# A change to a kernel

A Trainium2 kernel in raw Bass. Each change is traced through the code before it is run; then its result is given, and at the end why.

## The inputs

From the reference program:

~~~python
D_MODEL = 1024
BATCH = 1
SEQ = 128
DEPTH = 2
DEC_BATCH = 1
DEC_SEQ = 1024
PAST_LEN = 128
GRID_W = 64
N_MIXERS = 2
N_DIFF_LAYERS = (DEPTH + 1) // 2
N_GQA_LAYERS = DEPTH // 2
DIFF_HEADS = 8
DIFF_HEAD_DIM = 64
DIFF_WIDTH = DIFF_HEADS * 2 * DIFF_HEAD_DIM
GQA_HEADS = 16
GQA_KV_HEADS = 4
GQA_GROUP = GQA_HEADS // GQA_KV_HEADS
GQA_HEAD_DIM = 64
GQA_Q_WIDTH = GQA_HEADS * GQA_HEAD_DIM
GQA_KV_WIDTH = GQA_KV_HEADS * GQA_HEAD_DIM
ROPE_DIM = 64
ROPE_THETA = 10000.0
D_FF = 2816
CONV_WIDTH = 3
Q_BLOCK = 128
NORM_EPS = 1e-6
N_MOD = 6
kernel_name = "hybrid_diffattn_gqa_convffn_dit_step"
_drawn_inputs = setup_inputs
def setup_inputs(seed: int = 0) -> dict:
    key = jax.random.key(seed)
    ks = jax.random.split(key, 25)
    nrm = lambda k, shape: jax.random.normal(k, shape, jnp.float32)
    dh2 = 2 * DIFF_HEAD_DIM
    return {
        "x_prompt": nrm(ks[0], (BATCH, SEQ, D_MODEL)),
        "x_sample": nrm(ks[1], (DEC_BATCH, DEC_SEQ, D_MODEL)),
        "cache_k_diff": nrm(ks[2], (DEC_BATCH, N_DIFF_LAYERS, DIFF_HEADS, PAST_LEN, dh2)),
        "cache_v_diff": nrm(ks[3], (DEC_BATCH, N_DIFF_LAYERS, DIFF_HEADS, PAST_LEN, dh2)),
        "cache_k_gqa": nrm(ks[4], (DEC_BATCH, N_GQA_LAYERS, GQA_KV_HEADS, PAST_LEN, GQA_HEAD_DIM)),
        "cache_v_gqa": nrm(ks[5], (DEC_BATCH, N_GQA_LAYERS, GQA_KV_HEADS, PAST_LEN, GQA_HEAD_DIM)),
        "c": nrm(ks[6], (DEC_BATCH, D_MODEL)),
        "c_ctx": nrm(ks[7], (D_MODEL,)),
        "mod_w": nrm(ks[8], (DEPTH, D_MODEL, N_MOD * D_MODEL)) * D_MODEL ** -0.5,
        "mod_b": nrm(ks[9], (DEPTH, N_MOD * D_MODEL)) * 0.02,
        "norm_attn": 1.0 + 0.05 * nrm(ks[10], (DEPTH, D_MODEL)),
        "norm_ffn": 1.0 + 0.05 * nrm(ks[11], (DEPTH, D_MODEL)),
        "w_qkv_diff": nrm(ks[12], (N_DIFF_LAYERS, D_MODEL, 3 * DIFF_WIDTH)) * D_MODEL ** -0.5,
        "w_o_diff": nrm(ks[13], (N_DIFF_LAYERS, DIFF_WIDTH, D_MODEL)) * DIFF_WIDTH ** -0.5,
        "lambda_diff": 0.1 * nrm(ks[14], (N_DIFF_LAYERS, 4, DIFF_HEAD_DIM)),
        "subln_diff": 1.0 + 0.05 * nrm(ks[15], (N_DIFF_LAYERS, dh2)),
        "w_qkv_gqa": nrm(ks[16], (N_GQA_LAYERS, D_MODEL, GQA_Q_WIDTH + 2 * GQA_KV_WIDTH)) * D_MODEL ** -0.5,
        "w_o_gqa": nrm(ks[17], (N_GQA_LAYERS, GQA_Q_WIDTH, D_MODEL)) * GQA_Q_WIDTH ** -0.5,
        "q_norm_gqa": 1.0 + 0.05 * nrm(ks[18], (N_GQA_LAYERS, GQA_HEAD_DIM)),
        "k_norm_gqa": 1.0 + 0.05 * nrm(ks[19], (N_GQA_LAYERS, GQA_HEAD_DIM)),
        "w_up": nrm(ks[20], (DEPTH, D_MODEL, 2 * D_FF)) * D_MODEL ** -0.5,
        "conv_w": nrm(ks[21], (DEPTH, CONV_WIDTH, 2 * D_FF)) * CONV_WIDTH ** -0.5,
        "conv_b": nrm(ks[22], (DEPTH, 2 * D_FF)) * 0.02,
        "w_down": nrm(ks[23], (DEPTH, D_FF, D_MODEL)) * D_FF ** -0.5,
        "final_norm": 1.0 + 0.05 * nrm(ks[24], (D_MODEL,)),
    }
def setup_inputs(seed=0):
    import zlib
    import numpy as np
    out = dict(_drawn_inputs(seed))
    spreads = {}
    factors = {'cache_k_gqa': 5.487, 'cache_v_gqa': 5.064, 'q_norm_gqa': 8.0, 'conv_b': 3.801}
    for name, (base, spread) in spreads.items():
        noise = np.random.default_rng([zlib.crc32(name.encode()), seed]).standard_normal(out[name].shape)
        drawn = base * np.exp(spread * noise) if base else spread * noise
        out[name] = __import__('jax').numpy.asarray(drawn.astype(out[name].dtype))
    for name, factor in factors.items():
        out[name] = (out[name] * factor).astype(out[name].dtype)
    return out
~~~

## The kernel

This version passes the check below. Parts that the changes do not touch are left out, as marked.

~~~python
from collections import namedtuple
from contextlib import ExitStack
import numpy as np
import concourse.bass as bass
from concourse import mybir
F32 = mybir.dt.float32
F32R = mybir.dt.float32r
ALU = mybir.AluOpType
ACT = mybir.ActivationFunctionType
AX = mybir.AxisListType
P = 128
D = 1024
KC = D // P
NS = 1024
NP = 128
T = NS + NP
TT = T // P
NB = 384
NN = T // NB
PAST = 128
# ... lines 21 to 54 left out
            place, turns = "AB"[turns % 2], turns + 1
            self.place[use], self.prior[use] = place, count.get(place, 0)
            count[place] = count.get(place, 0) + 1
    def bank(self, use):
        return {"A": WORK, "B": WORK + 1}[self.place[use]]
    def done(self, use):
        return self.order[use] + 1
    def wait_free(self, eng, free, use):
        if self.prior[use]:
            eng.wait_ge(free[self.place[use]], self.prior[use])
    def wait_read(self, eng, free, use):
        eng.wait_ge(free[self.place[use]], self.prior[use] + 1)
class Chain:
    def __init__(self, eng, sem, value=0):
        self.eng, self.sem, self.value = eng, sem, value
    def __call__(self, ins):
        ins.then_inc(self.sem, 1)
        self.value = self.value + 1
        self.eng.wait_ge(self.sem, self.value)
def chunks(ap):
    return ap.rearrange("(k p) n -> p k n", p=P)
class Shared:
    pass
def build(nc, a):
    ctx = ExitStack()
    g = Shared()
    g.nc, g.a, g.stack = nc, a, ctx
    with ctx:
        sb = lambda n, s, d=F32: ctx.enter_context(nc.sbuf_tensor(n, s, d))
        g.PS = ctx.enter_context(nc.psum_tensor("psum", [P, 8, 512], F32))
        g.ident = sb("ident", [P, P])
        g.ones_d = sb("ones_d", [P, 1])
        g.ones_v = sb("ones_v", [P, 1])
        g.ones_h = sb("ones_h", [P, 2])
        g.half = sb("half", [P, 4])
        g.par = sb("par", [P, PC_END])
        g.mod = sb("mod", [P, 2 * NMOD, 2])
        g.sc = sb("sc", [P, KC, 32])
        g.coef = sb("coef", [P, 4, KC, 2])
        g.lam = sb("lam", [P, 4])
        with nc.sbuf_tensor("raw_h", [P, KC, T], F32) as g.raw_h, nc.sbuf_tensor("raw_l", [P, KC, T], F32) as g.raw_l:
            pass
        g.Hh = sb("Hh", [P, KC, T], F32R)
        g.Hl = sb("Hl", [P, KC, T], F32R)
        g.x_save = nc.dram_tensor("x_save", [P, KC, T], F32, kind="Internal").ap()
        g.wr = sb("wr", [P, 2, KC, P])
        g.wh = sb("wh", [P, 2, KC, P], F32R)
        g.wl = sb("wl", [P, 2, KC, P], F32R)
        g.one = sb("one", [P, 1])
        g.y_out = [ctx.enter_context(nc.semaphore(f"y_out{i}")) for i in range(2)]
        g.oh_save = nc.dram_tensor("oh_save", [HEADS, P, T], F32, kind="Internal").ap()
        g.act_save = nc.dram_tensor("act_save", [FC, P, T], F32, kind="Internal").ap()
        g.ol_save = nc.dram_tensor("ol_save", [HEADS, P, T], F32, kind="Internal").ap()
        with ExitStack() as s:
            g.x = s.enter_context(nc.sbuf_tensor("x_a", [P, KC, T], F32))
            phase_input(g)
        for layer in range(2):
            with ExitStack() as s:
                (phase_diff_attention, phase_gqa_attention)[layer](g)
            with ExitStack() as s:
                with nc.sbuf_tensor(f"tf_{layer}", [P, 3, 2, 4, NB], F32R) as tf:
                    g.tf = tf
                g.x = s.enter_context(nc.sbuf_tensor(f"x_{layer}", [P, KC, T], F32))
                with nc.sbuf_tensor(f"rest_{layer}", [P, 2 * 4 * NB], F32) as rest:
                    g.rest = rest
                phase_trunk(g, layer)
PC_C, PC_CTX, PC_NA, PC_NF, PC_FIN, PC_SUB, PC_QN, PC_KN = 0, 8, 16, 32, 48, 56, 57, 58
PC_MB = P
PC_CW = 2 * P
PC_CB = PC_CW + 2 * 3 * 2 * FC
PC_END = PC_CB + 2 * 2 * FC
def scope(g, name, sbufs, sems, shared=None, reused=False):
    s = ExitStack()
    held = {n: s.enter_context(g.nc.sbuf_tensor(f"{name}_{n}", shape, dt)) for n, (shape, dt) in sbufs.items()}
    for n in sems.split():
        if reused:
            held[n] = g.nc.alloc_semaphore(name=f"{name}_{n}")
        elif shared is None:
            held[n] = s.enter_context(g.nc.semaphore(f"{name}_{n}"))
        else:
            if n not in shared:
                shared[n] = g.stack.enter_context(g.nc.semaphore(n))
            held[n] = shared[n]
    if reused:
        s.callback(g.nc.all_engine_barrier)
        s.callback(g.nc.clear_and_free_semaphores, [held[n] for n in sems.split()])
    return namedtuple("Phase", held)(**held), s
def product(pe, out, w_hi, w_lo, m_hi, m_lo, start, stop):
    pe.matmul(out, w_hi, m_hi, start=start, stop=False)
    pe.matmul(out, w_lo, m_hi, start=False, stop=False)
    return pe.matmul(out, w_hi, m_lo, start=False, stop=stop)
def linear_bank(g, pe, bank, wh, wl, n, half=None):
    ks = range(KC) if half is None else range(half * KC // 2, (half + 1) * KC // 2)
    for k in ks:
        last = product(pe, g.PS[:, bank, 0:NB], wh[:, k, :], wl[:, k, :], g.Hh[:, k, n * NB:(n + 1) * NB],
                       g.Hl[:, k, n * NB:(n + 1) * NB], k == ks[0], k == ks[-1])
    return last
def normed_banks(g, pe, norm, n, units, ks=range(KC)):
    for k in ks:
# ... lines 154 to 158 left out
def load_out_weights(g, eng, layer, m, sem, dst=None):
    if dst is None:
        dst = g.wr[:, m % 2, :, :]
    if layer == 0:
        eng.dma_start(dst, chunks(g.a.w_o_diff[0])[:, :, m * P:(m + 1) * P]).then_inc(sem, 16)
        return
    rows = g.a.w_o_gqa[0].rearrange("(p u i d) n -> u d p i n", p=2, u=2, i=4)
    for u in range(2):
        for p in range(2):
            eng.dma_start(dst[u * DH:(u + 1) * DH, 4 * p:4 * p + 4, :],
# ... lines 169 to 199 left out
def store_output(g, pool, b, h, p, last, y, start):
# ... lines 201 to 206 left out
    else:
        hi, lo = b.yh[:, 0:n * P], b.yl[:, 0:n * P]
        pool.wait_ge(b.y_out, 16 * pieces + 16)
# ... lines 210 to 212 left out
    if not last:
        pool.wait_ge(b.y_split, pieces + start + 2)
        for save, part in ((g.oh_save, hi), (g.ol_save, lo)):
            pool.dma_start(save[bass.ds(h, 1), :, cols].rearrange("o p t -> (o p) t"), part.bitcast(F32)).then_inc(b.y_out, 16)
# ... lines 217 to 236 left out
class Norm:
    def __init__(self, g, b, index, which, order, stat_banks, full=None):
        self.g, self.b, self.index, self.which, self.order = g, b, index, which, order
# ... lines 240 to 248 left out
    def square(self, act, e):
        m, n = self.order[e]
        c = self.q0 + e
        if m:
            if sums_before(self.order, e) >= 2:
                act.wait_ge(self.b.acc_d, self.a0 + sums_before(self.order, e) - 1)
            dst = self.sq[:, sums_before(self.order, e) % 2, :]
        else:
            dst = self.acc[:, n, :]
        act.activation(dst, self.g.x[:, m, n * NB:(n + 1) * NB], ACT.Square).then_inc(self.b.sq_d, 1)
# ... lines 259 to 336 left out
def phase_input(g):
    nc, a, PS = g.nc, g.a, g.PS
    b, stack = scope(g, "in", {
        "rows": ([P, 5, P], F32), "xn": ([P, 3, D], F32), "sq": ([P, D], F32), "ss": ([P, TT], F32),
# ... lines 341 to 350 left out
    with stack, nc.Block() as block:
        @block.sync
        def _(sp):
# ... lines 354 to 370 left out
            for dst, src in loads:
                sp.dma_start(dst, src).then_inc(b.rows_in, 16)
# ... lines 373 to 383 left out
            sp.wait_ge(b.x_e, 2 * TT)
# ... lines 385 to 387 left out
        def _(act):
# ... lines 389 to 404 left out
            for t in range(6, TT):
# ... lines 406 to 413 left out
        def _(pool):
# ... lines 415 to 419 left out
            pool.memset(g.ones_d[:, :], 1.0 / D).then_inc(b.const, 1)
# ... lines 421 to 431 left out
            for t in range(3, TT):
# ... lines 433 to 443 left out
        def _(pe):
# ... lines 445 to 461 left out
            for k in range(KC):
# ... lines 463 to 467 left out
                if 3 + k < TT:
# ... lines 469 to 476 left out
            pe.wait_ge(b.x_e, 2 * TT)
# ... lines 478 to 484 left out
        def _(dve):
# ... lines 486 to 499 left out
            def guard(n):
                dve.wait_ge(b.x_sq, 3 * n + 3)
                dve.tensor_scalar(b.ms[:, n, :], b.ss[:, 3 * n:3 * n + 3], 1.0 / D, EPS, ALU.mult, ALU.add).then_inc(b.ms_d, 1)
# ... lines 503 to 514 left out
            dve.wait_ge(b.x_e, 2 * TT)
# ... lines 516 to 581 left out
def phase_trunk(g, layer):
    nc, PS = g.nc, g.PS
    w_up, w_down = chunks(g.a.w_up[layer]), chunks(g.a.w_down[layer])
    gate_o, gate = NMOD * layer + G_A, NMOD * layer + G_F
    b, stack = scope(g, f"ff{layer}", {
        "t1": ([P, 2, 4, NB], F32R), "dr": ([P, 2, D], F32), "dh": ([P, 2, D], F32R), "dl": ([P, 2, D], F32R),
        "u": ([P, 2, PADT + 2], F32), "c": ([P, 4, PADT], F32), "ev": ([P, 3, NB], F32),
        "ms": ([P, NN, 3], F32), "r": ([P, NN, 3], F32), "fss": ([P, TT], F32), "fms": ([P, TT], F32), "fr": ([P, TT], F32)},
# ... lines 590 to 597 left out
    y_out = g.y_out
# ... lines 599 to 673 left out
            eng.wait_ge(w_in[i], 2 * cw + 16 * (p + 1))
        a11, a12, a21, a22 = (flat(g.wr[:, v, 4 * h:4 * h + 4, :]) for v in range(2) for h in range(2))
        s1, s2, s3, s4 = (sum_part(i) for i in range(4))
        eng.tensor_tensor(s1, a21, a22, ALU.add).then_inc(b.summed, 1)
        eng.tensor_tensor(s3, a11, a21, ALU.subtract).then_inc(b.summed, 1)
        eng.wait_ge(b.summed, done + 1)
        eng.tensor_tensor(s2, s1, a11, ALU.subtract).then_inc(b.summed, 1)
        eng.wait_ge(b.summed, done + 3)
        eng.tensor_tensor(s4, a12, s2, ALU.subtract).then_inc(b.summed, 1)
    def c_slot(p, v):
        return b.c[:, 2 * (p % 2) + v, :]
    def w_slot(tiles, q):
        i = down_slot(q)
        tile = tiles[i // 2 % 2]
        return tile[:, i // 4, 512 * (i % 2):512 * (i % 2) + 512]
    def dn_raw(q):
        return w_slot((b.dr, g.wr.rearrange("p s k n -> p s (k n)")), q)
    def dn_high(q):
        return w_slot((b.dh, g.wh.rearrange("p s k n -> p s (k n)")), q)
    def dn_low(q):
        return w_slot((b.dl, g.wl.rearrange("p s k n -> p s (k n)")), q)
    def chain(k):
        if k < 8:
            return b.c[:, k // 2, 512 * (k % 2):512 * (k % 2) + 512]
        return flat(b.ev)[:, 512 * (k - 8):512 * (k - 8) + 512] if k < 10 else g.rest[:, 6 * NB:6 * NB + 512]
    def w_form(q):
        return chain(DOWN_UNIT[q][1]) if down_name(q) in ("P5", "P6", "P3") else dn_raw(q)
    def block(row, n):
        if row < 2 * KC:
            return (g.raw_h, g.raw_l)[row // KC][:, row % KC, n * NB:(n + 1) * NB]
        i = row - 2 * KC
        return g.rest[:, i * NB:(i + 1) * NB] if n == 0 else b.u[:, i // 3, i % 3 * NB:(i % 3 + 1) * NB]
    def act_ring(i):
        return b.c[:, i % 2, i % 4 // 2 * NB:(i % 4 // 2 + 1) * NB]
    def t_raw(q):
        k = DOWN_UNIT[q][1]
        return {"low": lambda: act_ring(ring_place(q)), "high": lambda: act_ring(ring_place(q)),
                "P3": lambda: block(HALF + k, 0), "P2": lambda: block(HALF + k, 1), "P7": lambda: block(k, 0)}\
            .get(down_name(q), lambda: block(k, 1))()
    def t_place(q):
        if q < 8:
            return q % 4, (N1, N0)[q // 4]
        return q % KC, N2
    def t_high_of(q):
        row, cols = t_place(q)
        return g.Hh[:, row, cols]
    def t_low_of(q):
# ... lines 721 to 729 stand in the diff
        eng.wait_ge(b.dk, q + 1)
    with stack, nc.Block() as engines:
        @engines.sync
        def _(sp):
            def load_up(p, v):
                col = v * FC + p
                sp.dma_start(g.wr[:, v, :, :], w_up[:, :, col * P:(col + 1) * P]).then_inc(w_in[v], 16)
            def next_gate(p):
                if p >= FC:
                    return
                sp.wait_ge(b.w_lo, SPLIT_AT[p - 1, "A1"])
                if p > CLASSIC:
                    sp.wait_ge(b.summed, 4 * (p - CLASSIC))
                load_up(p, 0)
            def next_value(p):
                if p >= FC:
                    return
                sp.wait_ge(b.w_lo, SPLIT_AT[p - 1, "A2"])
                load_up(p, 1)
            def store(p):
                sp.wait_ge(b.prod, p + 1)
                sp.dma_start(g.act_save[p, :, 0:NS], c_slot(p, 1)[:, 0:NS]).then_inc(stored[p % 2], 16)
                sp.dma_start(g.act_save[p, :, NS:T], c_slot(p, 1)[:, NS + 1:PADT]).then_inc(stored[p % 2], 16)
            def load_down(q):
                i, k = DOWN_UNIT[q]
                prior, cols = down_prior(q), slice(512 * (DOWN[i] == "high"), 512 * (DOWN[i] == "high") + 512)
                if prior is None:
                    sp.wait_ge(b.w_lo, SPLIT_AT[LAST, ("S12", "A1", "S34", "A2")[down_slot(q) // 2]])
                    sp.wait_ge(b.summed, 4 * (FC - CLASSIC))
                else:
                    sp.wait_ge(b.dn_lo, 2 * prior + 1)
                if DOWN[i] in ("low", "high"):
                    sp.dma_start(dn_raw(q), w_down[:, k, cols]).then_inc(dw_in[down_slot(q)], 16)
                    return
                for j, (below, right) in enumerate(W_TERMS[DOWN[i]]):
                    if j:
                        if DOWN[i] == "P5":
                            sp.wait_ge(b.dn_lo, 2 * FC)
                        else:
                            sp.wait_ge(b.dn_lo, 2 * (DOWN_FIRST[DOWN.index("P3")] + k) + 1)
                    sp.dma_start(chain(k) if j else dn_raw(q), w_down[:, HALF * below + k, 512 * right:512 * right + 512])\
                        .then_inc(dw_in[down_slot(q)], 16)
            def load_act(q):
                i, k = DOWN_UNIT[q]
                if DOWN[i] not in ("low", "high"):
                    return
                j = ring_place(q)
# ... lines 777 to 829 left out
                sp.dma_start(g.x_save[:, :, cols], g.x[:, :, cols]).then_inc(b.saved, 16)
            next_gate(1)
            next_value(1)
            next_gate(2)
            for p in range(1, LAST):
                next_value(p + 1)
                store(p - 1)
                next_gate(p + 2)
            load_down(0)
            load_down(1)
            store(LAST - 1)
            load_act(0)
            load_act(1)
            load_down(2)
            load_act(2)
            load_down(3)
            load_act(3)
            for q in range(4, UNITS_DN):
                if nx and q in (115, 116):
                    load_next(q - 115)
                load_down(q)
                load_act(q)
                if q == 7:
                    store(LAST)
                    sp.wait_ge(b.mm, MM_AT[LAST, "P4"])
                if q in X_BACK_AT:
                    load_back(X_BACK_AT[q])
                if q in ROWS_AT and q > 7:
                    load_row(ROWS_AT[q])
                if q == 7:
                    for row in (4, 5, 6):
                        load_row(row)
                if nx and q in (98, 100):
                    save_next(q == 98, 0)
                if nx and q in (116, 118):
                    save_next(q == 118, 1)
            if nx:
                for j in range(2):
                    sp.wait_ge(b.w_lo, SPLITS + 1 + j)
                    load_gqa_weights(g, sp, LATER_UNITS[j], j, w_in[j])
                for half in range(2):
                    save_next(half, 2)
                sp.wait_ge(b.saved, 16 * (NN + 6))
                for j in range(2):
                    sp.wait_ge(w_in[j], 2 * cw + 16 * (FC + 2 + j))
            else:
                for t in range(TT):
                    sp.wait_ge(b.y_d, t + 1)
                    dst = g.a.y_sample[0, t * P:(t + 1) * P, :] if t < QT else g.a.y_prompt[0, :, :]
                    sp.dma_start(dst, y_tile(t)).then_inc(y_out[t % 2], 16)
                sp.wait_ge(y_out[0], 16 * 5)
                sp.wait_ge(y_out[1], 16 * 4)
        @engines.scalar
        def _(act):
            def out_hi(m):
                if m >= 4:
                    act.wait_ge(w_in[m % 2], cw * (1 if m >= 6 else 2))
                if m < 6:
                    act.wait_ge(b.wo_mm, WO_END[m - 2])
                act.activation(wo_high(m), wo_raw(m), ACT.Copy).then_inc(b.w_hi, 1)
            def form_hi(p, name):
                if name[0] == "A":
                    v = int(name[1]) - 1
                    act.wait_ge(w_in[v], 2 * cw + 16 * (p + 1))
                    if p == 0:
                        act.wait_ge(b.wo_mm, WO_END[4 + v])
                    elif p <= CLASSIC:
                        act.wait_ge(b.mm, MM_AT[p - 1, ("gate", "val")[v]])
                    else:
                        act.wait_ge(b.mm, MM_AT[p - 1, ("G", "P4")[v]])
                else:
                    act.wait_ge(b.summed, 4 * (p - CLASSIC) + (3 if name == "S12" else 4))
                    if p == CLASSIC:
                        act.wait_ge(b.wo_mm, WO_END[6 if name == "S12" else 7])
                    else:
                        act.wait_ge(b.mm, MM_AT[p - 1, "P6" if name == "S12" else "P3"])
                raw, hi, _ = form_block(name)
                act.activation(hi, raw, ACT.Copy).then_inc(b.w_hi, 1)
            def square(e):
                act.wait_ge(b.added, e + 1)
                nf.square(act, e)
            def tail_out(p, v, bank):
                u = b.u[:, v, :]
                act.activation(u[:, 1 + 2 * NB:1 + NS], PS[:, bank, 0:NS - 2 * NB], ACT.Copy)
                act.activation(u[:, 2 + NS:2 + NS + NP], PS[:, bank, NS - 2 * NB:NB], ACT.Copy).then_inc(b.copied, 1)
            def u_free(p, v):
                if p:
                    act.wait_ge(b.conv, 3 * (2 * (p - 1) + v) + 3)
            def classic_out(p, v):
                act.wait_ge(b.mm, MM_AT[p, ("gate", "val")[v]])
                u_free(p, v)
                act.activation(b.u[:, v, 1:1 + 2 * NB].rearrange("p (n t) -> p n t", n=2), PS[:, 3 * v:3 * v + 2, 0:NB], ACT.Copy)
                tail_out(p, v, 3 * v + 2)
            def piece_out(p, name):
                step, i, last = {"p1": ("P1", 0, "C11"), "p5": ("P5", 1, "C22"), "u2": ("P6", 2, "C12")}[name]
                act.wait_ge(b.mm, MM_AT[p, step])
                if p > CLASSIC:
                    act.wait_ge(b.joined, ADD_AT[p - 1, last])
                act.activation(b.ev[:, i, :], PS[:, pair_banks(p)[CHAIN[step]], 0:NB], ACT.Copy).then_inc(b.copied, 1)
            def third_out(p, v):
                act.wait_ge(b.mm, MM_AT[p, "GV"[v]])
# ... lines 931 to 973 left out
            def final_square(t):
# ... lines 975 to 979 left out
                act.activation(halves(b.c[:, 3, 0:D]), turned(t), ACT.Square, accum_out=b.fss[:, t:t + 1]).then_inc(b.sq_d, 1)
# ... lines 981 to 1036 left out
            for q in range(3, UNITS_DN):
                down_hi(q)
                act_hi(q)
                if not nx:
                    if q == 100:
                        act.wait_ge(b.dn_lo, 2 * CHAIN_DEAD)
                        act.dma_start(b.c[:, 2, 0:D], g.a.final_norm.partition_broadcast(P)).then_inc(b.fw_in, 16)
# ... lines 1044 to 1057 left out
            if not nx:
                for t in range(4, TT):
# ... lines 1060 to 1071 left out
        def _(pool):
# ... lines 1073 to 1121 left out
            else:
                for t in range(TT):
# ... lines 1124 to 1126 left out
        def _(pe):
# ... lines 1128 to 1196 left out
                    if step in ("P7", "P3"):
                        pe.wait_ge(b.w_lo, SPLIT_AT[p, "S34"])
                    if p == CLASSIC and FORMS[step][1] in ("T1", "T2", "T3"):
                        pe.wait_ge(b.t_lo, T_LOW_AT[FORMS[step][1], 3])
                    if p == CLASSIC and step == "P4":
                        pe.wait_ge(b.t4_lo, 4)
                    if step in OPENS:
                        bank_free(p, CHAIN[step])
                    if step == "P6":
                        pe.wait_ge(b.copied, COPY_AT[p, "p1"])
                    if step == "P3":
                        pe.wait_ge(b.copied, COPY_AT[p, "p5"])
                    if step == "P7":
                        pe.wait_ge(b.copied, COPY_AT[p, "u2"])
                    if step == "P4":
                        pe.wait_ge(b.joined, ADD_AT[p, "C22"])
                    quarter(step, bank[CHAIN[step]])
            def down_bank_free(i):
                bank, last = DOWN_EVEN[i], pair_banks(LAST)
                if bank in pair_banks(LAST - 1).values():
                    pe.wait_ge(b.copied, COPY_AT[LAST - 1, "C21"])
                    pe.wait_ge(b.joined, ADD_AT[LAST - 1, "C12"])
                elif bank == 0:
                    pe.wait_ge(b.copied, COPY_AT[LAST, "G"])
                else:
                    pe.wait_ge(b.copied, COPY_AT[LAST, "C21"])
            def down(q):
                i, k = DOWN_UNIT[q]
                name = DOWN[i]
                row, cols = t_place(q)
                last = k == (FC if name in ("low", "high") else HALF) - 1
                pe.wait_ge(b.dn_lo, 2 * q + 2)
                if i == 1 and k == 0:
                    pe.wait_ge(b.copied, COPY_AT[LAST, "V"])
                    pe.wait_ge(b.joined, ADD_AT[LAST, "C12"])
                hi, lo, mh, ml = dn_high(q), dn_low(q), g.Hh[:, row, cols], g.Hl[:, row, cols]
                for j in range(4):
                    if k == 0:
                        if i == 0:
                            down_bank_free(j)
                        elif i > 1:
                            pe.wait_ge(b.dn_add, 4 * (i - 2) + j + 1)
                    out = PS[:, (DOWN_EVEN, DOWN_ODD)[i % 2][j], 0:NB]
                    fresh, w = name in DOWN_OPENS, slice(j * P, (j + 1) * P)
                    pe.matmul(out, hi[:, w], mh, start=fresh and k == 0, stop=False, skip_group_check=not fresh)
                    pe.matmul(out, lo[:, w], mh, start=False, stop=False, skip_group_check=not fresh)
                    done = pe.matmul(out, hi[:, w], ml, start=False, stop=last, skip_group_check=not fresh)
# ... lines 1244 to 1250 stand in the diff
                done.then_inc(b.xt, 1)
            first_ups()
            for p in range(1, CLASSIC):
                classic(p)
            for p in range(CLASSIC, FC):
                strassen(p)
            for q in range(UNITS_DN):
                down(q)
                if not nx:
                    if q in (104, 107, 110, 113, 116, 119):
                        final_turn((q - 104) // 3)
                    continue
                if q == 104:
                    pe.wait_ge(b.dn_add, N1_DONE)
                if q in NX_STAT:
                    n, step = NX_STAT[q]
                    if step == 0:
                        nx.mean(pe, n)
                    else:
                        nx.spread(pe, n)
            if not nx:
                for t in range(6, TT):
                    final_turn(t)
                return
            pe.wait_ge(b.w_lo, SPLITS + 1)
            pe.wait_ge(b.dn_add, N1_DONE)
            pe.wait_ge(b.xr_d, nx.k0 + KC)
            normed_banks(g, pe, nx, 0, [(0, 3)])
            pe.wait_ge(b.w_lo, SPLITS + 2)
            linear_bank(g, pe, 5, g.wh[:, 1], g.wl[:, 1], 0)
            nx.mean(pe, 2)
            normed_banks(g, pe, nx, 1, [(0, 4)], range(4))
            nx.spread(pe, 2)
            normed_banks(g, pe, nx, 1, [(0, 4)], range(4, KC))
            pe.wait_ge(b.dn_add, 4 * len(DOWN))
            linear_bank(g, pe, 6, g.wh[:, 1], g.wl[:, 1], 1)
            normed_banks(g, pe, nx, 2, [(0, 1)])
        @engines.vector
        def _(dve):
            def conv(p, v, step):
                n = 3 * (2 * p + v)
                col = PC_CW + layer * 3 * 2 * FC + v * FC + p
                tap = g.par[:, col + step * 2 * FC:col + step * 2 * FC + 1]
                at = PC_CB + layer * 2 * FC + v * FC + p
                c, u = c_slot(p, v), b.u[:, v, :]
                if step == 0:
                    if p < CLASSIC:
# ... lines 1298 to 1330 left out
                if e >= len(WO_AHEAD):
                    dve.wait_ge(b.wo_mm, wo_done(e))
                add_gated(g, dve, m, n, WO_BANK[e % 6], gate_o).then_inc(b.added, 1)
            def w_low(q):
                dve.wait_ge(b.dn_hi, 2 * q + 1)
                dve.tensor_tensor(dn_low(q), w_form(q), dn_high(q).bitcast(F32), ALU.subtract).then_inc(b.dn_lo, 1)
            def act_lo(q):
                dve.wait_ge(b.dn_hi, 2 * q + 2)
                dve.tensor_tensor(t_low_of(q), t_raw(q), t_high_of(q).bitcast(F32), ALU.subtract).then_inc(b.dn_lo, 1)
            def unit_low(q):
                w_low(q)
                act_lo(q)
            def unit_sums(q):
                i, k = DOWN_UNIT[q]
                name = DOWN[i]
                if name in W_SUMS:
                    dve.wait_ge(dw_in[down_slot(q)], down_loads(q))
                    raw, held = dn_raw(q), chain(k)
                    if name in ("P6", "P3"):
                        before = {"P6": "P5", "P3": "P6"}[name]
                        dve.wait_ge(b.dn_sum, sums_through(DOWN_FIRST[DOWN.index(before)] + k))
                        dve.wait_ge(b.dn_lo, 2 * (DOWN_FIRST[DOWN.index(before)] + k) + 1)
                    out, first, second, op = {"P5": (held, held, raw, ALU.add), "P6": (held, held, raw, ALU.subtract),
                                              "P3": (held, raw, held, ALU.subtract), "P7": (raw, raw, held, ALU.subtract)}[name]
                    dve.tensor_tensor(out, first, second, op).then_inc(b.dn_sum, 1)
                if name in T_SUMS:
                    before = {"P5": "P1", "P6": "P5", "P7": "P5", "P4": "P6"}[name]
                    dve.wait_ge(b.dn_lo, 2 * (DOWN_FIRST[DOWN.index(before)] + k) + 2)
                    dve.wait_ge(*((b.rows0, 16 * HALF) if name == "P5" else (b.rows1, 16 * (FC - HALF + 6))))
                    if name in ("P6", "P4"):
                        dve.wait_ge(b.dn_sum, sums_through(DOWN_FIRST[DOWN.index(before)] + k, True))
                    out, first = {"P5": (block(k, 1), block(k, 0)), "P6": (block(k, 1), block(HALF + k, 0)),
                                  "P7": (block(k, 0), block(HALF + k, 0)), "P4": (block(k, 1), block(HALF + k, 1))}[name]
                    dve.tensor_tensor(out, first, out, ALU.subtract).then_inc(b.dn_sum, 1)
            def add_down(i, j):
                half, n = DOWN_TO[i]
                if j == 0:
                    dve.wait_ge(b.dk, DOWN_FIRST[i + 1])
                    if i in X_BACKS:
                        dve.wait_ge(x_back[X_BACKS.index(i) % 2], 16 * (X_BACKS.index(i) // 2 + 1))
                    else:
                        dve.wait_ge(b.dn_add, 4 * i)
                add_gated(g, dve, 4 * half + j, n, (DOWN_EVEN, DOWN_ODD)[i % 2][j], gate).then_inc(b.dn_add, 1)
            def final_mean(t):
                dve.wait_ge(b.sq_d, 24 + t + 1)
                dve.tensor_scalar(b.fms[:, t:t + 1], b.fss[:, t:t + 1], 1.0 / D, EPS, ALU.mult, ALU.add).then_inc(b.ms_d, 1)
            def final_scale(t):
# ... lines 1378 to 1385 stand in the diff
                for k in ks:
                    norm.scale(dve, n, k)
                    if k:
                        norm.low(dve, n, k - 1)
                if k == KC - 1:
                    norm.low(dve, n, k)
            for e in range(24):
                add_out(e)
                if e == 17:
                    nf.guard(dve, 0)
                if e == 21:
                    nf.guard(dve, 1)
                if e in NORM_AT and e < 23:
                    dve.wait_ge(b.added, e + 1)
                    normal(nf, NORM_AT[e][0][0], [k for _, k in NORM_AT[e]])
            dve.wait_ge(b.added, 24)
            normal(nf, 1, range(2, 4))
            nf.guard(dve, 2)
            normal(nf, 1, range(4, KC))
            normal(nf, 2, range(KC))
            dve.wait_ge(b.hi_d, 2 * KC)
            dve.wait_ge(b.lo_d, 2 * KC)
            def t_sums(name, steps):
                for step in steps:
                    for k in range(4):
                        if step == 0 and name == "T2":
                            dve.wait_ge(b.t_vec, T_STEP0["T1"] + 8 + k + 1)
                        if step == 0 and name == "T4":
                            dve.wait_ge(b.t_lo, T_LOW_AT["T1", k])
                            dve.wait_ge(b.t_vec, T_STEP0["T2"] + 4 + k + 1)
                        t_sum(dve, name, k, step)
            def t_low(name, sem):
                for k in range(4):
                    dve.wait_ge(b.t_hi, T_HIGH_AT[name, k])
                    hi, lo = token_form(name)
                    dve.tensor_tensor(lo[:, k, :], t_part(name, k), hi[:, k, :].bitcast(F32), ALU.subtract).then_inc(sem, 1)
            def form_low(p, name):
                dve.wait_ge(b.w_hi, SPLIT_AT[p, name])
                raw, hi, lo = form_block(name)
                dve.tensor_tensor(lo, raw, hi.bitcast(F32), ALU.subtract).then_inc(b.w_lo, 1)
            t_sums("T1", (0, 1))
            form_low(1, "A1")
            t_sums("T1", (2,))
            t_sums("T2", (0, 1))
            form_low(1, "A2")
            dve.wait_ge(b.w_lo, wo_split(7))
            t_sums("T3", (0, 1, 2))
# ... lines 1433 to 1435 left out
            form_low(2, "A1")
            for name in ("T1", "T2", "T3"):
                t_low(name, b.t_lo)
            t_sums("T4", (0, 1))
            form_low(2, "A2")
            t_low("T4", b.t4_lo)
            for p in range(1, CLASSIC):
                convs(p, 0)
                convs(p, 1)
                mult(p)
            for p in range(CLASSIC, FC):
                if p > CLASSIC:
                    convs(p - 1, 1)
                    mult(p - 1)
                if p < LAST:
                    form_sums(dve, p + 1)
                for name in ADDS:
                    join(p, name)
                if p < LAST:
                    convs(p, 0)
            unit_low(0)
            conv(LAST, 0, 0)
            conv(LAST, 0, 1)
            unit_low(1)
            conv(LAST, 0, 2)
            unit_low(2)
            conv(LAST, 1, 0)
            conv(LAST, 1, 1)
            unit_low(3)
            conv(LAST, 1, 2)
            mult(LAST)
            for q in range(4, UNITS_DN):
                if q + 2 < UNITS_DN:
                    unit_sums(q + 2)
                unit_low(q)
                i = DOWN_UNIT[q][0] - 1
                at = q - DOWN_FIRST[i + 1] - (3 if i == len(DOWN) - 2 else 7)
                if i >= 0 and 0 <= at < 4:
                    add_down(i, at)
                if not nx:
                    if q in (111, 114, 117, 120):
                        final_mean((q - 111) // 3)
                    if q in (112, 115, 118):
                        final_scale((q - 112) // 3)
                    continue
                if q in NX_GUARD:
                    nx.guard(dve, NX_GUARD[q])
# ... lines 1483 to 1496 stand in the diff
                normal(nx, 1, range(4, KC))
                nx.guard(dve, 2)
                dve.wait_ge(b.dn_add, KC * NN)
                normal(nx, 2, range(KC))
def rope_swap(eng, dst, src, sem):
    for blk in range(4):
        for half in range(2):
            to, of = 32 * blk + 16 * half, 32 * blk + 16 * (1 - half)
            eng.dma_start(dst[to:to + 16, :], src[of:of + 16, :]).then_inc(sem, 16)
SWAP = 16 * 8
def rotate_step(step, link, dve, x, lo_part, hi_part, off, width, cos, sin, rot=None):
    s = slice(off, off + NS)
    rot = lo_part[:, s].bitcast(F32) if rot is None else rot
    if step == 0:
        link(dve.tensor_tensor(x[:, s], x[:, s], cos[:, :], ALU.mult))
    elif step == 1:
        link(dve.tensor_tensor(rot, rot, sin[:, :], ALU.mult))
    elif step == 2:
        link(dve.tensor_tensor(x[:, s], x[:, s], rot, ALU.add))
    elif step == 3:
        link(dve.tensor_copy(hi_part[:, 0:width], x[:, 0:width]))
    else:
        link(dve.tensor_tensor(lo_part[:, 0:width], x[:, 0:width], hi_part[:, 0:width].bitcast(F32), ALU.subtract))
ROPE_STEPS = 5
def banks(g, m, t):
    return g.PS[:, 3 * m:3 * m + 3, 0:NB] if t < QT else g.PS[:, 3 * m, 0:P]
def like_banks(row, t):
    return row.rearrange("p (n t) -> p n t", n=NN) if t < QT else row[:, 0:P]
def keys(t):
    return NKEY if t < QT else P
TILES = QT + 1
STEPS = TILES + 1
def groups_of(t):
    return [(0, 3), (3, 3), (6, 3)] if t < QT else [(0, 1)]
PAIRS = [(0, 2), (2, 2), (4, 2), (6, 2), (8, 1)]
def transposes(g, pe, out, row, c0, n):
    for c in range(n):
        last = pe.transpose(out[:, c * P:(c + 1) * P], row[:, (c0 + c) * P:(c0 + c + 1) * P], g.ident[:, :])
    return last
def value_chunk(t0, c):
    return c if t0 < QT else KW // P - 1
def phase_diff_attention(g):
    nc, a, PS = g.nc, g.a, g.PS
    w = chunks(a.w_qkv_diff[0])
    b, stack = scope(g, "da", {
        "cos": ([P, NS], F32), "sin": ([P, NS], F32),
        "q": ([P, T], F32), "k": ([P, KW], F32), "vt": ([P, T], F32),
# ... lines 1544 to 1546 left out
        "pt": ([P, TT, 2 * P], F32), "o": ([P, 2, 2 * P], F32), "sq": ([P, 2, 2 * P], F32), "y": ([P, 2, 2 * P], F32),
        "yh": ([P, 2 * P], F32R), "yl": ([P, 2 * P], F32R), "ck": ([P, P], F32),
        "nb": ([P, 2], F32), "l": ([P, 2], F32), "rl": ([P, 1], F32), "c2": ([P, 1], F32), "el": ([P, TT], F32),
        "ms": ([P, 5, 2], F32), "r": ([P, 5, 2], F32), "wsub": ([P, 1], F32)},
        "tab w_in w_hi w_lo free0 free1 ahead mw_in coef full s_mm nmax exp prob rope kswap qswap turned"
        " ck_in cv_in ck_d ko_out v_out ms_d r_d y_d y_out sub soft y_split wo_in0 wo_in1 wo_hi wo_lo o_in", reused=True)
# ... lines 1553 to 1647 left out
    with stack, nc.Block() as block:
        @block.sync
        def _(sp):
# ... lines 1651 to 1712 left out
            sp.wait_ge(b.y_out, 32 * len(PAIRS) * LAST + 16)
# ... lines 1714 to 1720 left out
        def _(act):
# ... lines 1722 to 1725 left out
            def projected(use, src, sem, tile=None):
                h, x, n = use[1:]
                dst, off = {"k": (b.k, PAST), "q": (b.q, 0), "v": (b.vt, 0)}[x]
                done = act.activation(dst[:, off + n * NB:off + (n + 1) * NB], src[:, 0:NB], ACT.Copy, scale=SCALE if x == "q" else 1.0)
# ... lines 1730 to 1751 left out
            def keys_out(use):
                if use[0] == "ko":
                    if use[1]:
                        act.wait_ge(b.ck_in, 16 * use[1] + 16)
                    dst = b.ck[:, :]
                else:
                    dst = b.k[:, 0:PAST]
                act.wait_ge(b.full, ring.done(use))
                act.activation(dst, spot(use), ACT.Copy).then_inc(b.ck_d, 1)
# ... lines 1761 to 1824 left out
        def _(pool):
# ... lines 1826 to 1839 left out
            pool.dma_start(b.sin[:, :], a.rope_sin).then_inc(b.y_out, 16)
# ... lines 1841 to 1987 left out
        def _(dve):
# ... lines 1989 to 2001 left out
            dve.wait_ge(b.y_out, 16)
# ... lines 2003 to 2078 left out
def load_gqa_weights(g, eng, x, slot, sem):
    w, dst = chunks(g.a.w_qkv_gqa[0]), g.wr[:, slot, :, :]
    if x[0] == "Q":
        for u in range(2):
            col = DH * x[1] + 4 * DH * (x[1] // 4) + 4 * DH * u
            eng.dma_start(dst[:, :, u * DH:(u + 1) * DH], w[:, :, col:col + DH]).then_inc(sem, 16)
    else:
        col = D + (2 * P if x[0] == "V" else 0) + x[1] * P
        eng.dma_start(dst, w[:, :, col:col + P]).then_inc(sem, 16)
# ... lines 2088 to 2136 left out
def phase_gqa_attention(g):
    nc, a, PS = g.nc, g.a, g.PS
    b, stack = scope(g, "ga", {
        "cos": ([P, NS], F32), "sin": ([P, NS], F32), "q": ([P, 2, T], F32), "rot": ([P, NS], F32), "sq": ([P, T], F32),
        "nqh": ([P, 2, T], F32R), "nql": ([P, 2, T], F32R), "nkh": ([P, 2, KW], F32R), "nkl": ([P, 2, KW], F32R),
        "v": ([P, 2, KW // P, P], F32), "e": ([P, 2, NKEY], F32), "pt": ([P, 2, TT, 2 * P], F32),
        "yb": ([P, 2, 2 * P], F32), "y": ([P, 2, 2 * P], F32), "yh": ([P, 2 * P], F32R), "yl": ([P, 2 * P], F32R),
        "nm": ([P, 3, 2], F32), "l": ([P, 4, 2], F32), "rl": ([P, 2, 2], F32), "wq": ([P, 1], F32),
        "r": ([P, 2, TT, 2], F32)},
        "tab w_in0 w_in1 w_hi w_lo free0 free1 full free2 free3 free4 ahead side sq_d ck_in ck_d cv_in ko_d v_st k_st ms_d r_d normed kswap swap rope"
        " s_two s_mm mx nmax exp q_d rl_d pv_out y_d y_split y_out wq_d wo_in0 wo_in1 wo_hi wo_lo o_in")
# ... lines 2148 to 2156 left out
    rk = b.y[:, 0, 0:4 * TT].rearrange("p (u t m) -> p u t m", u=2, t=TT)
# ... lines 2158 to 2179 left out
    with stack, nc.Block() as block:
        @block.sync
        def _(sp):
# ... lines 2183 to 2236 left out
            sp.wait_ge(b.y_out, 32 * len(PAIRS) * (HEADS - 1) + 16)
# ... lines 2238 to 2244 left out
        def _(act):
# ... lines 2246 to 2252 left out
            def copy_out(use, dst, cols, parts=1):
                act.wait_ge(b.full, ring.done(use))
                src = ring.bank(g, use)[:, 0:cols]
                act.activation(dst, src.rearrange("p (n t) -> p n t", n=parts) if parts > 1 else src, ACT.Copy)\
# ... lines 2257 to 2298 left out
            def side_out(name, dst, cols, sem):
                act.wait_ge(b.side, SIDE[name])
                act.activation(dst, PS[:, 4, cols], ACT.Copy).then_inc(sem, 1)
# ... lines 2302 to 2372 left out
        def _(pool):
# ... lines 2374 to 2378 left out
            def root(x):
# ... lines 2380 to 2383 left out
                pool.tensor_tensor(root_of(x), root_of(x), g.half[:, 0:1].to_broadcast([P, 2 * TT]), ALU.pow).then_inc(b.r_d, 1)
# ... lines 2385 to 2388 left out
            pool.dma_start(b.sin[:, :], a.rope_sin).then_inc(b.y_out, 16)
# ... lines 2390 to 2410 left out
        def _(pe):
# ... lines 2412 to 2417 left out
            def mean_squares(out, sq, done):
                pe.wait_ge(b.sq_d, done)
                for t in range(TT):
                    last = pe.matmul(out[:, 2 * t:2 * t + 2], sq[:, t * P:(t + 1) * P], g.ones_h[:, :], start=True, stop=True)
                return last
            def key_roots(p):
# ... lines 2424 to 2426 left out
                for t in range(TT):
# ... lines 2428 to 2493 left out
            mean_squares(PS[:, 0, 0:2 * TT], ksq, NN).then_inc(b.side, 1)
# ... lines 2495 to 2501 left out
            mean_squares(PS[:, 5, 0:2 * TT], b.sq, 2 * NN).then_inc(b.side, 1)
# ... lines 2503 to 2506 left out
            mean_squares(PS[:, 0, 0:2 * TT], ksq, 3 * NN).then_inc(b.side, 1)
# ... lines 2508 to 2524 left out
            for j in range(HEADS):
                for s in range(STEPS):
# ... lines 2527 to 2539 left out
                    for use in gqa_filler(j, s):
                        if use[0] == "Q":
                            project(use[:2], *use[2:])
                        elif use[0] == "QS":
                            ring.wait_free(pe, free, use)
                            mean_squares(ring.bank(g, use)[:, 0:2 * TT], b.sq, 3 * NN + NN * use[1]).then_inc(b.full, 1)
# ... lines 2546 to 2551 left out
        def _(dve):
# ... lines 2553 to 2567 left out
            def key_guard(p):
                dve.wait_ge(b.side, SIDE[f"KS{p}"])
                guard(("K", p), PS[:, 0, 0:2 * TT]).then_inc(b.ms_d, 1)
# ... lines 2571 to 2609 left out
            dve.wait_ge(b.y_out, 16)
# ... lines 2611 to 2613 left out
            guard(("Q", 0), PS[:, 5, 0:2 * TT]).then_inc(b.ms_d, 1)
# ... lines 2615 to 2621 left out
            for j in range(HEADS):
                for s in range(STEPS):
# ... lines 2624 to 2631 left out
                    for use in gqa_previous(j, s):
                        if use[0] == "QS":
                            dve.wait_ge(b.full, ring.done(use))
                            guard(("Q", use[1]), ring.bank(g, use)[:, 0:2 * TT]).then_inc(free[ring.place[use]], 1)
# ... lines 2636 to 2657 left out
OUTPUTS = {"y_prompt": (1, NP, D), "y_sample": (1, NS, D), "new_k_diff": (1, 1, 8, NP, P), "new_v_diff": (1, 1, 8, NP, P),
# ... lines 2659 to 2671 left out
~~~

## The check

Each version is built for the chip and then run in the instruction-level simulator with its race detector on. The run must end, and the outputs must be finite and agree with the reference within bounds. A version can fail by a data race, a semaphore race, a deadlock, NaN or inf, wrong values, a read of memory that it has not written, or a refusal by the build. The simulator fills memory that was never written with NaN and refuses most reads of bytes that still belong to an earlier tile. The race detector takes semaphore waits and drains, with what follows from them, as order. Queue order serves between TensorE's matmuls and transposes, except in the row-tile case below; on another engine it does not order a compute instruction's write after an earlier compute instruction's read, whatever the distance. It also counts as data races, when nothing orders them, two engines on one PSUM bank and 32-partition quadrant, reads included; two matmuls from different row tiles of one tiling mode into one bank and quadrant; and two Pool instructions in which different Q7 cores both read or both write the same 16 partitions, the cores being counted from each operand's start partition. A wait on an engine's compute instruction covers its earlier compute instructions. Most reads of SBUF or PSUM bytes last written under another tensor's name are refused, padding included.

## Change 1, to the kernel above

~~~diff
--- before.py
+++ after.py
@@ -721,9 +721,9 @@
         row, cols = t_place(q)
         return g.Hl[:, row, cols]
     def y_tile(t):
-        return g.rest[:, t % 2 * D:(t % 2 + 1) * D]
+        return g.rest[:, t % 2 * D:(t % 2 + 1) * D] if t % 4 < 2 else b.u[:, t % 2, 0:D]
     def turned(t):
-        return PS[:, 2:4, :] if t % 2 == 0 else PS[:, 4:6, :]
+        return PS[:, 6:8, :] if t == TT - 1 else PS[:, 2:4, :] if t % 2 == 0 else PS[:, 4:6, :]
     def halves(ap):
         return ap.rearrange("p (n c) -> p n c", n=2)
     def unit_done(eng, q):
@@ -1244,7 +1244,7 @@
                 done.then_inc(b.dk, 1)
             def final_turn(t):
                 pe.wait_ge(b.dn_add, N1_DONE if t < 6 else 4 * len(DOWN))
-                if t >= 2:
+                if 2 <= t < TT - 1:
                     pe.wait_ge(b.y_d, t - 1)
                 for k in range(KC):
                     done = pe.transpose(turned(t)[:, k // 4, k % 4 * P:(k % 4 + 1) * P], g.x[:, k, t * P:(t + 1) * P], g.ident[:, :])
@@ -1378,8 +1378,8 @@
                 dve.wait_ge(b.r_d, NN + t + 1)
                 if t == 0:
                     dve.wait_ge(b.fw_in, 16)
-                if t >= 2:
-                    dve.wait_ge(y_out[t % 2], 16 * (t // 2))
+                if t >= 4:
+                    dve.wait_ge(y_out[t % 2], 16 * (t // 2 - 1))
                 dve.scalar_tensor_tensor(halves(y_tile(t)), turned(t), b.fr[:, t:t + 1], halves(b.c[:, 2, 0:D]), ALU.mult,
                                          ALU.mult).then_inc(b.y_d, 1)
             def normal(norm, n, ks):
@@ -1483,14 +1483,13 @@
                 for n, k in NX_SCALE.get(q, ()):
                     normal(nx, n, (k,))
             if not nx:
-                for t in range(3, 6):
-                    if t > 3:
-                        final_mean(t)
-                    final_scale(t)
+                final_scale(3)
+                final_mean(4)
+                final_scale(4)
             for j in range(4):
                 add_down(len(DOWN) - 1, j)
             if not nx:
-                for t in range(6, TT):
+                for t in range(5, TT):
                     final_mean(t)
                     final_scale(t)
             if nx:
~~~

### Trace

1. The diff, hunk by hunk.
 - `y_tile(t)`: tiles with t % 4 of 2 or 3 (t = 2, 3, 6, 7) move from `g.rest` to `b.u[:, t % 2, 0:D]`. Tiles 0, 1, 4, 5, 8 stay in `g.rest`.
 - `turned(t)`: t = 8 moves from PSUM banks 2:4 to banks 6:8.
 - `final_turn`: the wait `pe.wait_ge(b.y_d, t - 1)` now covers t = 2 to 7 only.
 - `final_scale`: the wait on `y_out[t % 2]` starts at t = 4, with value `16 * (t // 2 - 1)`.
 - DVE tail: final_mean(5) and final_scale(5) move behind the four `add_down(len(DOWN) - 1, j)`.

2. Sizes and legality. `g.rest` holds 2 * 4 * 384 = 3072 columns and the y tiles' use of it ends at 2048. `b.u` is [P, 2, PADT + 2]; it takes positions up to 1 + NS + 1 + NP, so 1024 columns fit. DVE writes fp32 to SBUF, and the sync queue stores fp32 from SBUF to DRAM. PSUM slice 6:8 has the same [P, 2, 512] shape as before. Nothing is allocated, so there is no space question.

3. Does a live reader of `b.u` remain when y_tile(2) and y_tile(3) are written? `block(row, 1)` puts rows 16 to 21 in `b.u`: rows 16 to 18 in half 0 and rows 19 to 21 in half 1. FC = 22 and HALF = 11 give two full products and seven half products, 2 * 22 + 7 * 11 = 121 units, q = 0 to 120. The order of `DOWN` is left out, so the worst case is taken: the last product reads `block(HALF + k, 1)` for q = 110 + k. Rows 16, 17 and 18 then belong to q = 115, 116 and 117. `final_scale(2)` comes at q = 118 and writes half 0. It waits for `b.r_d`, which follows the `ms_d` of final_mean(2), issued at q = 117 after unit_low(117). `unit_low` itself waits on `dn_hi`, so the ScalarE reads are finished too.

4. Half 1 is written by final_scale(3) after the loop. final_mean(3) is issued at q = 120 after unit_low(120), and the r_d wait covers everything DVE issued before it. If P4 is last instead, unit_sums reads row 21 at q = 118 at the latest, which the same wait covers. The row-load DMAs into `b.u` are behind the `rows1` total that the sums wait for. No overlap is left in the printed lines.

5. Banks 6:8 for t = 8. PE waits `b.dn_add >= 4 * len(DOWN)` = 36, meaning all DVE reads of down banks are complete. The down matmuls precede on the same PE queue. Tile 8 has its own banks, so the dropped y_d wait protected banks 2:4, which it no longer touches. Tiles 6 and 7 keep their waits for y_d 5 and 6, so they do not overwrite 4 and 5 early. DVE and ScalarE readers of tile 8 use it after its transposes: final_mean waits on `sq_d`, then scale waits on `r_d`. PE writing 6:8 while DVE reads 4:6 is a different bank. This place closes.

6. Can the moved tile 5 deadlock? PE at q = 119 runs final_turn(5), waiting for y_d >= 4. That is final_scale(3), which DVE issues straight after its loop, needing only the transposes of t = 3 at q = 113. PE then runs down(120), dk reaches 121, and the last `add_down` calls pass. final_scale(4) before them needs final_turn(4) at q = 116, whose wait y_d >= 3 comes from final_scale(2) at q = 118 on DVE, and that waits on nothing later. final_scale(5) needs final_turn(5) and the wait for `y_out[1] >= 16`. For t = 6 PE waits for dn_add 36 and y_d 5, both produced before DVE waits for tile 6. No cycle is visible.

7. The output semaphore. SP issues, for each t, `sp.wait_ge(b.y_d, t + 1)` and then a store `.then_inc(y_out[t % 2], 16)`. There is no wait on `y_out` between the stores until the final 80 and 64. The only pacing in the old code was in `final_scale`: t = 2 waited for `y_out[0] >= 16`, so y_d = 3, and with it the store of tile 2, came after store 0 had landed. Each y_out semaphore had one DMA in flight.

8. Run the new code on y_out[0]. final_scale(0) gives y_d 1 and store 0 is issued. final_scale(2) has no y_out wait, writes `b.u` half 0, and gives y_d 3; store 2 is issued, also adding to y_out[0]. final_scale(4) reuses `g.rest[:, 0:D]` and waits for `y_out[0] >= 16 * (2 - 1)` = 16. Can store 2 be in flight before that wait is met? Nothing printed makes SP, DVE, ScalarE, Pool or PE wait for store 0 in between: final_turn(2) waits on `y_d` 1, which is the scale's completion and not the store's.

9. The Trainium skill's DMA page, "Why a DMA increments its semaphore by 16", states that up to 16 engines each post their own +1 and that two DMAs in flight on one semaphore can satisfy a wait for the first with the second's early completions. It asks for one semaphore per in-flight slot. Here 16 can be, say, 10 increments of store 0 and 6 of store 2, while store 0 still reads `g.rest[:, 0:D]`. Issue from one queue does not order their completion, by the same page. So the wait can be met by different increments.

10. The other trips repeat it. t = 5 waits for y_out[1] >= 16 with stores 1 and 3 outstanding. t = 6 waits for y_out[0] >= 32 with stores 0, 2 and 4 possible, and t = 8 waits for 48 with stores up to 6 possible. The final waits for 80 and 64 are full totals and are sound.

11. Weighing. The `b.u` reuse, banks 6:8 and the reordered tail close. The thresholds count correctly only if same-parity stores complete in order, and the old pacing from t = 2 on was what kept a single store outstanding per semaphore. The ambiguous wait first stands at final_scale(4). The overwrite of `g.rest` under store 0 is its consequence, so a semaphore race is forecast ahead of a data race.

Verdict before the run: it fails with a semaphore race (chance of passing: 8 in 100).

### Result

The version failed with a semaphore race.

~~~text
SemaphoreRace: DVE (I-38273) waits for semaphore $100 y_out0 >= 16, which can be met by SP (I-28909) (incremented it to 16) and also by SP (I-28913) (incremented it to 32): on hardware the wait may pass after either.
~~~

## Trying a fix

Step 8 found it: the wait for `y_out0 >= 16` is `final_scale(4)`, and the SP increments to 16 and 32 are stores 0 and 2. A repair must order same-parity stores; SP can do that, leaving DVE four tiles. Step 10's later waits need it too.

~~~diff
--- before.py
+++ after.py
@@ -876,4 +876,6 @@
                 for t in range(TT):
                     sp.wait_ge(b.y_d, t + 1)
+                    if t >= 2:
+                        sp.wait_ge(y_out[t % 2], 16 * (t // 2))
                     dst = g.a.y_sample[0, t * P:(t + 1) * P, :] if t < QT else g.a.y_prompt[0, :, :]
                     sp.dma_start(dst, y_tile(t)).then_inc(y_out[t % 2], 16)
~~~

SP now issues store `t` only after all earlier stores of its parity have landed, so every increment beyond a DVE count follows the counted ones. `final_scale(4)` to `final_scale(8)` wait for 16, 16, 32, 32 and 48, the stores that free their tiles. SP waits only on stores already issued, so no cycle arises, and no semaphore is added. A race over `b.u` or banks 6:8 in left-out lines remains the main risk. Chance of passing: 91 in 100.

The patched version passed the check.

The run confirms that ordering same-parity stores on SP removes the reported race, and that the check finds no fault in `b.u` or banks 6:8 behind it; the patched version was not run on a chip. The patch cures the fault and keeps all four tiles. It gives up overlap between stores of one parity, which a semaphore for each tile slot would keep. Ordering same-parity stores is therefore one repair and not, as the try says, a must: with a semaphore for each slot, no store is counted on the semaphore of a store that may still be in flight. No hunk of the change was tested alone.

## Why change 1 failed

The deciding rule is in the Trainium skill's DMA page: the engines of one DMA post their increments separately, so two DMAs in flight on one semaphore can mix theirs, and a partial total does not tell which has landed. Before the change, the wait in `final_scale` from t = 2 protected these lines, since it held back `y_d` and with it the next store of that parity. By the same page a chip could be harmed: the wait may pass while a tile about to be overwritten is still being read. That was not tried on a chip.

The trace in hindsight. The forecast was right. Steps 7 to 9 decided it, by finding that the old waits from t = 2 on kept one store in flight on each semaphore and that the new ones from t = 4 on do not. Step 3 bounded the order of `DOWN`, which is left out, by a worst case; step 5 took the contents of the down banks and the ScalarE code for tile 8 partly from left-out lines. The patched version keeps banks 6:8 for tile 8, both halves of `b.u` and the reordered tail, and it passed, which settles those for the checker.

To carry over. When a change adds buffers to a DMA store rotation and relaxes the reuse wait, check for each wait that every store on its semaphore which it does not count is ordered after the wait or after the counted stores have landed; otherwise a partial total such as 16 of a possible 32 does not identify which store finished. Several stores may be in flight on one semaphore where the wait is for their full total.
